# A change to a kernel

A Trainium2 kernel in Tile. Each change is traced through the code before it is run; then its result is given, and at the end why.

## The inputs

From the reference program:

~~~python
D_MODEL = 1024
BATCH = 1
SEQ = 256
DEPTH = 2
N_MIXERS = 2
N_ATTN_LAYERS = (DEPTH + 1) // 2
N_CONV_LAYERS = DEPTH // 2
RMS_EPS = 1e-6
HEAD_DIM = 64
N_Q_HEADS = D_MODEL // HEAD_DIM
N_KV_HEADS = 4
GROUP = N_Q_HEADS // N_KV_HEADS
WINDOW = 128
ROT_DIM = HEAD_DIM // 4
ROPE_THETA = 500000.0
QKV_DIM = (N_Q_HEADS + 2 * N_KV_HEADS) * HEAD_DIM
NEG_INF = -1e30
CONV_WIDTH = 3
PEER_HEADS = 8
N_KEYS = 128
N_EXPERTS = N_KEYS * N_KEYS
PEER_TOPK = 16
QUERY_DIM = 256
QUERY_HALF = QUERY_DIM // 2
TOKEN_BLOCK = 128
DEPTH_2 = 1
A_HEADS = 8
A_HEAD_DIM = 64
A_WIDTH = A_HEADS * A_HEAD_DIM
MOBA_BLOCK = 256
MOBA_TOPK = 3
MOBA_Q_CHUNK = 32
B_HEADS = 8
B_NOPE = 64
B_ROPE = 32
B_V = 64
B_WIDTH = B_HEADS * B_V
Q_LORA = 256
KV_LORA = 128
MLA_Q_BLOCK = 128
PEER_NKEYS = 128
PEER_EXPERTS = PEER_NKEYS * PEER_NKEYS
PEER_HALF = 128
PEER_QDIM = 2 * PEER_HALF
PEER_TOKEN_CHUNK = 128
ROPE_THETA_2 = 10000.0
IN_TOTAL = 3 * A_WIDTH + Q_LORA + KV_LORA + B_ROPE + 2 * D_MODEL
def setup_inputs(seed=0):
    out = dict(first_inputs(seed))
    for name, value in second_inputs(seed + 1).items():
        if name != "x":
            out[name + "_2"] = value
    return out
def setup_inputs(seed=0):
    import zlib
    import numpy as np
    out = dict(_drawn_inputs(seed))
    spreads = {}
    factors = {'norm_ffn': 3.209,
     'attn_q_norm': 3.907,
     'attn_k_norm': 3.449,
     'attn_sinks': 3.59,
     'mix_norm_g_2': 8.0,
     'q_norm_g_2': 8.0,
     'kv_norm_g_2': 8.0,
     'ffn_norm_g_2': 44.783,
     'final_norm_g_2': 7.45}
    for name, (base, spread) in spreads.items():
        noise = np.random.default_rng([zlib.crc32(name.encode()), seed]).standard_normal(out[name].shape)
        drawn = base * np.exp(spread * noise) if base else spread * noise
        out[name] = __import__('jax').numpy.asarray(drawn.astype(out[name].dtype))
    for name, factor in factors.items():
        out[name] = (out[name] * factor).astype(out[name].dtype)
    return out
~~~

## The kernel

This version passes the check below. Parts that the changes do not touch are left out, as marked.

~~~python
import itertools
import math
from contextlib import ExitStack
import numpy as np
import concourse.bass as bass
import concourse.tile as tile
from concourse import mybir
from concourse._compat import with_exitstack
F32 = mybir.dt.float32
F32R = mybir.dt.float32r
F16 = mybir.dt.float16
B16 = mybir.dt.bfloat16
I32 = mybir.dt.int32
U32 = mybir.dt.uint32
AF = mybir.ActivationFunctionType
ALU = mybir.AluOpType
AX = mybir.AxisListType
P = 128
S = 256
NTB = 2
D = 1024
KT = D // P
EPS = 1e-6
NEG = -1e30
CH = 1024
BIG = 4096
NH0, NKV0, HD = 16, 4, 64
ROT = 16
PH = 8
TOPK = 16
NKEY = 128
NQ = 8
JQ = NKEY // NQ
GSC = 2.0 ** 15
CONSTS = [("ident", P), ("cos0", NTB * ROT // 2), ("sin0", NTB * ROT // 2),
# ... lines 36 to 39 left out
OFF = {}
# ... lines 41 to 44 left out
NCONST = _o
TWO_PI_PARTS = []
# ... lines 47 to 53 left out
class Side:
    def __init__(self, k):
        self.k = k
        self.q = []
        self.debt = 0.0
    def add(self, cost, fn, search=False):
        self.q.append((cost, fn, search))
    def searching(self):
        return all(s for _, _, s in self.q[:2])
    def pump(self, budget):
        self.debt += budget
        with self.k.tc.issue_after(self.k.behind):
            while self.q and self.debt > 0:
                c, fn, _ = self.q.pop(0)
                fn()
                self.debt -= c
        if not self.q:
            self.debt = min(self.debt, 0.0)
    def spread(self, n):
        self.pump(sum(c for c, _, _ in self.q) / n)
    def flush(self):
        for _, fn, _ in self.q:
            fn()
        self.q = []
        self.debt = 0.0
class K:
    def __init__(self, ctx, tc):
        self.tc, self.nc = tc, tc.nc
        nc = self.nc
        pool = lambda name, bufs, **kw: ctx.enter_context(tc.tile_pool(name=name, bufs=bufs, **kw))
        self.one = pool("one", 1)
        self.raw = pool("raw", 5)
        self.spl = pool("spl", 5)
        self.quad = pool("quad", 1)
        self.big = pool("big", 3)
        self.w = pool("w", 2)
        self.sm = pool("sm", 24)
        self.ps_y = pool("ps_y", 4, space=bass.MemoryType.PSUM)
        self.ps_a = pool("ps_a", 2, space=bass.MemoryType.PSUM)
        self.ps_g = pool("ps_g", 2, space=bass.MemoryType.PSUM)
        self.n = 0
        self.behind = None
    def name(self, s):
        self.n += 1
        return f"{s}_{self.n}"
    def psy(self):
        return self.ps_y.tile([P, 512], F32, tag="y", name=self.name("psy"))
    def psa(self):
        return self.ps_a.tile([P, 512], F32, tag="a", name=self.name("psa"))
    def psg(self):
        return self.ps_g.tile([P, 512], F32, tag="g", name=self.name("psg"))
    def bigt(self, dt=F32):
        return self.big.tile([P, BIG], dt, tag="big", name=self.name("big"))
    def quadt(self):
        t = self.quad.tile([P, 4, BIG], F32, tag="quad", name=self.name("quad"))
        return [t[:, n] for n in range(4)], t
    def new_ring(self):
        self.ring, self.at = self.bigt(), 0
    def tmp(self):
        self.at = (self.at + 1) % 7
        return self.ring[:, self.at * 512:(self.at + 1) * 512]
    def bigr(self):
        t = self.bigt(F32R).rearrange("p (i k t) -> p i k t", i=2, t=S)
        return t[:, 0], t[:, 1]
    def wt(self):
        return self.w.tile([P, 512], F32, tag="wf", name=self.name("w"))
    def small(self, n, dt=F32):
        return self.sm.tile([P, 16], dt, tag="small", name=self.name("small"))[:, :n]
    def setup(self, consts, x, stage):
        nc = self.nc
        self.c = self.one.tile([P, NCONST], F32, tag="c", name="consts")
        a = OFF["g_mix0"][0] + 6 * KT
        nc.sync.dma_start(self.c[:, :a], consts[:, :a])
        self.ident = self.cv("ident")
        self.x = self.one.tile([P, NTB, D], F32, tag="x", name="x_sb")
        self.junk = self.one.tile([P, 512], F16, tag="junk", name="junk")
        self.ones = self.one.tile([P, P], F32, tag="ones", name="ones")
# ... lines 131 to 139 left out
            for n in range(2):
                self.norm_part(4 * n, 4)
        self.iota = self.one.tile([P, NKEY, 2], F16, tag="iota", name="iota")
        self.iota16 = self.one.tile([P, 16, 16], F16, tag="iota16", name="iota16")
    def masks_tile(self):
        self.masks = self.one.tile([P, 5 * P], B16, tag="masks", name="masks")
    def iotas(self, iot, masks):
        nc = self.nc
        for a, b in ((0, 512), (512, 640)):
            t = self.wt()
            nc.sync.dma_start(t[:, :b - a], masks[:, a:b])
            nc.vector.tensor_copy(self.masks[:, a:b], t[:, :b - a])
        t = self.wt()
        nc.sync.dma_start(t, iot)
        nc.vector.tensor_copy(self.iota.rearrange("p a b -> p (a b)"), t[:, :256])
        nc.vector.tensor_copy(self.iota16.rearrange("p a b -> p (a b)"), t[:, 256:])
    def cv(self, name):
        a, b = OFF[name]
        return self.c[:, a:b]
    def stream(self, src, n=CH, pool_l=False):
        nc = self.nc
        raw = self.raw.tile([P, CH], F32, tag="raw", name=self.name("raw"))[:, :n]
        nc.sync.dma_start(raw, src)
        h = self.spl.tile([P, CH], F32R, tag="h", name=self.name("h"))[:, :n]
        l = self.spl.tile([P, CH], F32R, tag="l", name=self.name("l"))[:, :n]
        nc.scalar.activation(h, raw, AF.Copy)
        eng = nc.gpsimd if pool_l else nc.vector
        ins = eng.tensor_sub(l, raw, h.bitcast(F32))
        if not pool_l:
            self.behind = ins.ins
        return h, l
    def new_squares(self):
        self.ss = self.small(2 * 4).rearrange("p (b n) -> p b n", b=NTB)
        self.nsq = 0
    def square(self, tb, n, xs):
        self.nsq = max(self.nsq, n + 1)
        self.nc.scalar.activation(self.junk[:, :xs.shape[-1]], xs, AF.Square,
                                  accum_out=self.ss[:, tb, n:n + 1])
    def squares(self):
        for n in range(2):
            for tb in range(NTB):
                self.square(tb, n, self.x[:, tb, n * 512:(n + 1) * 512])
    def rsqrt(self, v, n):
# ... lines 183 to 188 left out
        for _ in range(3):
# ... lines 190 to 199 left out
        return y
    def rstd(self, ss, width):
        ms = self.small(ss.shape[-1])
        self.nc.vector.tensor_scalar(ms, ss, 1.0 / width, EPS, op0=ALU.mult, op1=ALU.add)
        return self.rsqrt(ms, ss.shape[-1])
    def x_rstd(self):
        nc = self.nc
        ss = self.small(NTB)
        if self.nsq == 2:
            nc.vector.tensor_add(ss[:, :, None], self.ss[:, :, 0:1], self.ss[:, :, 1:2])
        else:
            nc.vector.tensor_reduce(ss, self.ss, axis=AX.X, op=ALU.add)
        return self.rstd(ss, D)
    def rms_scale(self, src, xn, width):
        nc = self.nc
        ss = self.small(NTB)
        nc.scalar.activation(xn[:, 0], src[:, 0], AF.Square, accum_out=ss[:, 0:1])
        nc.vector.scalar_tensor_tensor(xn[:, 1], src[:, 1], 1.0, src[:, 1], op0=ALU.mult,
                                       op1=ALU.mult, accum_out=ss[:, 1:2])
        r = self.rstd(ss, width)
        nc.scalar.activation(xn[:, 0], src[:, 0], AF.Identity, scale=r[:, 0:1])
        nc.vector.tensor_scalar_mul(xn[:, 1], src[:, 1], r[:, 1:2])
    def transpose_split(self, src, gain, kt, h, l, bank=None):
        nc = self.nc
        for k0 in range(0, kt, 2):
            nk = min(2, kt - k0)
            ps = (bank or self.psg)()
            p3 = ps.rearrange("p (k t) -> p k t", k=2)
            for k in range(nk):
                for tb in range(NTB):
                    o, a = p3[:, k, tb * P:(tb + 1) * P], src[:, tb, (k0 + k) * P:(k0 + k + 1) * P]
                    nc.tensor.transpose(o, a, self.ident)
            if gain is None:
                nc.scalar.activation(h[:, k0:k0 + nk], p3[:, :nk], AF.Copy)
                nc.vector.tensor_sub(l[:, k0:k0 + nk], p3[:, :nk], h[:, k0:k0 + nk].bitcast(F32))
            else:
                for k in range(nk):
                    g = gain[:, k0 + k:k0 + k + 1]
                    nc.scalar.activation(h[:, k0 + k], p3[:, k], AF.Identity, scale=g)
                    nc.vector.scalar_tensor_tensor(l[:, k0 + k], p3[:, k], g,
                                                   h[:, k0 + k].bitcast(F32),
                                                   op0=ALU.mult, op1=ALU.subtract)
    def hT_tiles(self):
        self.hT2 = self.one.tile([P, 2, KT, S], F32R, tag="hT", name=self.name("hT"))
        return self.hT2[:, 0], self.hT2[:, 1]
    GAINS = {"m0": "g_mix0", "p0": "g_ffn0", "m1": "g_mix1", "p1": "g_ffn1", "m2": "g_mix2",
             "p2": "g_ffn2"}
    def open_norm(self, stage):
        self.nt = None
        self.new_squares()
        if stage in self.GAINS:
            hl = self.bigr() if stage[0] == "p" else self.hT_tiles()
            self.nt = (self.cv(self.GAINS[stage]),) + tuple(hl)
    def norm_part(self, k0, nk, bank=None):
        if self.nt:
            g, h, l = self.nt
            self.transpose_split(self.x[:, :, k0 * P:(k0 + nk) * P], g[:, k0:k0 + nk], nk,
                                 h[:, k0:k0 + nk], l[:, k0:k0 + nk], bank)
    def normed(self):
        return self.nt[1:], self.x_rstd()
    def row(self, r, out):
        nc = self.nc
        t = self.wt()
        ps = self.psg()
        for tb in range(NTB):
            d = t[:, tb * P:(tb + 1) * P]
            nc.vector.tensor_scalar_mul(d, self.ident, r[:, tb:tb + 1])
            nc.tensor.matmul(ps[:, tb * P:(tb + 1) * P], self.ones, d, start=True, stop=True)
        nc.scalar.activation(out, ps[:, :S], AF.Copy)
    def p1(self, hT, W, n0, ps, tb, ks=None, first=True, last=True, outer=False):
        nc = self.nc
        hh, hl = hT
        ks = range(len(W)) if ks is None else ks
        parts = ((hh, 0), (hh, 1), (hl, 0))
        if outer:
            seq = [(x, part, k) for x, part in parts for k in ks]
        else:
            seq = [(x, part, k) for k in ks for x, part in parts]
        for n, (x, part, k) in enumerate(seq):
            nc.tensor.matmul(ps, x[:, k, tb * P:(tb + 1) * P], W[k][part][:, n0:n0 + 256],
                             start=first and n == 0, stop=last and n == len(seq) - 1)
    def p2(self, hT, W, n0, ps):
        nc = self.nc
        hh, hl = hT
        kt = len(W)
        for k, (wh, wl) in enumerate(W):
            a, b = wh[:, n0:n0 + P], wl[:, n0:n0 + P]
            nc.tensor.matmul(ps, a, hh[:, k, :], start=k == 0, stop=False)
            nc.tensor.matmul(ps, a, hl[:, k, :], start=False, stop=False)
            nc.tensor.matmul(ps, b, hh[:, k, :], start=False, stop=k == kt - 1)
    def load(self, parts, w, pool_l=False):
        out = []
        for src in parts:
            n = src.shape[-1]
            h, l = self.stream(src, n, pool_l)
            out += [(h[:, i:i + w], l[:, i:i + w]) for i in range(0, n, w)]
        return out
    def proj1(self, hT, src, pool_l=(False, False), outer=False):
        W = self.load([src[0]], 256, pool_l[0]) + self.load([src[1]], 256, pool_l[1])
        p3 = self.psa().rearrange("p (b n) -> p b n", b=NTB)
        for tb in range(NTB):
            self.p1(hT, W, 0, p3[:, tb], tb, outer=outer)
        return p3
    def proj2(self, hT, src, c, pool_l=(False, False)):
        p3 = self.psa().rearrange("p (k t) -> p k t", k=2)
        for n in range(2):
            self.p2(hT, self.load([src[2 * c + n]], P, pool_l[n]), 0, p3[:, n])
        return p3
    def out_early(self, yT, w, c, kt, bank):
        W = []
        for n in range((kt + 3) // 4):
            W += self.load([w[c][n]], 256)
        ps = [bank()[:, :256] for _ in range(NTB)]
        for tb in range(NTB):
            self.p1(yT, W, 0, ps[tb], tb, range(kt), True, False)
        return W, ps, kt
    def out_more(self, yT, w, c, e, kt):
        W, ps, k0 = e
        for n in range(len(W) // 4, (kt + 3) // 4):
            W += self.load([w[c][n]], 256)
        for tb in range(NTB):
            self.p1(yT, W, 0, ps[tb], tb, range(k0, kt), False, False)
        return W, ps, kt
    def add_out(self, yT, w, nxt, scale=None, early=()):
        nc = self.nc
        self.open_norm(nxt)
        for c in range(D // 256):
            if c < len(early):
                W, ps, kt = early[c]
                for n in range(len(W) // 4, 2):
                    W += self.load([w[c][n]], 256)
                for tb in range(NTB):
                    self.p1(yT, W, 0, ps[tb], tb, range(kt, KT), False, True)
            else:
                p3 = self.proj1(yT, w[c])
                ps = [p3[:, tb] for tb in range(NTB)]
            xs = self.x[:, :, c * 256:(c + 1) * 256]
            for tb in range(NTB):
                if scale is None:
                    nc.vector.tensor_add(xs[:, tb], ps[tb], xs[:, tb])
                else:
                    nc.vector.scalar_tensor_tensor(xs[:, tb], ps[tb], scale[:, tb:tb + 1],
                                                   xs[:, tb], op0=ALU.mult, op1=ALU.add)
            self.norm_part(2 * c, 2)
            for tb in range(NTB):
                self.square(tb, c, xs[:, tb])
    def rope(self, dst, src, cos, sin, half, nh):
# ... lines 347 to 353 left out
        sb = sin[:, :, None, :].to_broadcast([P, NTB, nh, half])
# ... lines 355 to 360 left out
        nc.vector.tensor_add(dst[:, :, :, half:2 * half], dst[:, :, :, half:2 * half], uv)
    def attn_pair(self, qT, kT, v, s, scale, sink, y):
        nc = self.nc
        s3 = s.rearrange("p (h n) -> p h n", h=2)
        scs = []
        for i in range(2):
            sc = self.psy()
            nc.tensor.matmul(sc[:, 0:P], qT[i][:, 0:P], kT[i][:, 0:P], start=True, stop=True)
            nc.tensor.matmul(sc[:, P:3 * P], qT[i][:, P:S], kT[i], start=True, stop=True)
            scs.append(sc)
        for i in range(2):
            for a, b, sc, mk in scale(i):
                nc.vector.scalar_tensor_tensor(s3[:, i, a:b], scs[i][:, a:b], sc, mk,
                                               op0=ALU.mult, op1=ALU.add)
        m = self.small(4).rearrange("p (b h) -> p b h", b=NTB)
        nc.vector.tensor_reduce(m[:, 0], s3[:, :, 0:P], axis=AX.X, op=ALU.max)
        nc.vector.tensor_reduce(m[:, 1], s3[:, :, P:3 * P], axis=AX.X, op=ALU.max)
        if sink is not None:
            sb = sink[:, None, :].to_broadcast([P, NTB, 2])
            nc.vector.tensor_max(m, m, sb)
        nm = self.small(4).rearrange("p (b h) -> p b h", b=NTB)
        nc.vector.tensor_scalar_mul(nm, m, -1.0)
        den = self.small(4).rearrange("p (b h) -> p b h", b=NTB)
        for i in range(2):
            nc.scalar.activation(s3[:, i, 0:P], s3[:, i, 0:P], AF.Exp, bias=nm[:, 0, i:i + 1],
                                 accum_out=den[:, 0, i:i + 1])
            nc.scalar.activation(s3[:, i, P:3 * P], s3[:, i, P:3 * P], AF.Exp,
                                 bias=nm[:, 1, i:i + 1], accum_out=den[:, 1, i:i + 1])
        e = None
        if sink is not None:
            e = self.small(4).rearrange("p (b h) -> p b h", b=NTB)
            nc.vector.tensor_add(e, nm, sb)
            nc.scalar.activation(e, e, AF.Exp)
        return lambda: self.attn_out(s3, v, den, e, y)
    def attn_out(self, s3, v, den, e, y):
        nc = self.nc
        if e is not None:
            nc.vector.tensor_add(den, den, e)
        rd = self.small(4).rearrange("p (b h) -> p b h", b=NTB)
        nc.vector.reciprocal(rd, den)
        pTs = []
        for i in range(2):
            pt = self.psy()
            for n in range(3):
                nc.tensor.transpose(pt[:, n * P:(n + 1) * P], s3[:, i, n * P:(n + 1) * P],
                                    self.ident)
            pT = self.tmp()
            nc.scalar.activation(pT[:, :3 * P], pt[:, :3 * P], AF.Copy)
            pTs.append(pT)
        pv = self.psg()[:, :4 * HD].rearrange("p (b h d) -> p b h d", b=NTB, h=2)
        for i in range(2):
            pT = pTs[i]
            nc.tensor.matmul(pv[:, 0, i], pT[:, 0:P], v[i](0), start=True, stop=True)
            nc.tensor.matmul(pv[:, 1, i], pT[:, P:2 * P], v[i](0), start=True, stop=False)
            nc.tensor.matmul(pv[:, 1, i], pT[:, 2 * P:3 * P], v[i](1), start=False, stop=True)
        nc.vector.tensor_mul(y, pv, rd[:, :, :, None].to_broadcast([P, NTB, 2, HD]))
    def mix0(self, w_qkv, w_o, nxt, tables):
        nc = self.nc
        b0, b1, b2, b3 = self.quadt()[0]
        yh, yl = self.bigr()
        self.new_ring()
        hT = self.nt[1:]
        W4 = []
        for n in range(2):
            for k in (2 * n, 2 * n + 1):
                self.norm_part(2 * k, 2, (self.psg, self.psa)[k % 2])
            W4 += self.load([w_qkv[4][n]], 256)
        self.squares()
        rx = self.x_rstd()
        self.masks_tile()
        own, band = self.masks[:, 2 * P:3 * P], self.masks[:, :2 * P]
        qkv = b0[:, :NTB * 1536].rearrange("p (b n) -> p b n", b=NTB)
        rq = b0[:, 3072:3072 + 32].rearrange("p (c b h) -> p c b h", c=4, b=NTB)
        qT = b1[:, :2048].rearrange("p (h t) -> p h t", t=S)
        kT = b1[:, 2048:3072].rearrange("p (h t) -> p h t", t=S)
        kd = b1[:, 3072:4096].rearrange("p (b g r d) -> p b g r d", b=NTB, g=4, r=2)
        ss = [b2[:, i * 768:(i + 1) * 768] for i in range(5)]
        y = b3[:, :2048].rearrange("p (b n) -> p b n", b=NTB)
        cos = self.cv("cos0").rearrange("p (b d) -> p b d", b=NTB)
        sin = self.cv("sin0").rearrange("p (b d) -> p b d", b=NTB)
        def head_norm(c, gain, p3):
            v = qkv[:, :, c * 256:(c + 1) * 256]
            v4 = v.rearrange("p b (h d) -> p b h d", d=HD)
            sq = self.tmp()
            for tb in range(NTB):
                s = sq[:, tb * 256:(tb + 1) * 256]
                nc.scalar.activation(s, p3[tb], AF.Square, scale=rx[:, tb:tb + 1])
                nc.vector.scalar_tensor_tensor(v4[:, tb], p3[tb].rearrange("p (h d) -> p h d", d=HD),
                                               rx[:, tb:tb + 1],
                                               gain[:, None, :].to_broadcast([P, 4, HD]),
                                               op0=ALU.mult, op1=ALU.mult)
            self.rope(v4, v4, cos, sin, ROT // 2, 4)
            ms = self.small(8)
            nc.vector.tensor_reduce(ms, sq.rearrange("p (g d) -> p g d", d=HD), axis=AX.X,
                                    op=ALU.add)
            r = self.rstd(ms, HD).rearrange("p (b h) -> p b h", b=NTB)
            return v4, r
        def attn(hp):
            g = hp // 2
            qs = [qT[i * HD:(i + 1) * HD, hp, :] for i in range(2)]
            ks = [kT[i * HD:(i + 1) * HD, g, :] for i in range(2)]
            vf = lambda kb: qkv[:, kb, 1280 + g * HD:1280 + (g + 1) * HD]
            r = lambda tb, i: rq[:, g, tb, (2 * hp + i) % 4:(2 * hp + i) % 4 + 1]
            return self.attn_pair(qs, ks, [vf, vf], ss[hp % 5],
                           lambda i: [(0, P, r(0, i), own), (P, 3 * P, r(1, i), band)],
                           self.cv("sink")[:, 2 * hp:2 * hp + 2],
                           y[:, :, hp * P:(hp + 1) * P].rearrange("p b (h d) -> p b h d", h=2))
        def outs(p):
            hp, fn = p
            fn()
            if hp % 2:
                k = slice(hp - 1, hp + 1)
                self.transpose_split(y[:, :, (hp - 1) * P:(hp + 1) * P], None, 2, yh[:, k], yl[:, k])
        def norm(c, p3):
            if c == 4:
                v4, r = head_norm(c, self.cv("kg"), p3)
                rb = r[:, :, :, None].to_broadcast([P, NTB, 4, HD])
                nc.vector.tensor_mul(kd[:, :, :, 0, :], v4, rb)
                nc.scalar.activation(kd[:, :, :, 1, :], kd[:, :, :, 0, :], AF.Copy)
            elif c == 5:
                for tb in range(NTB):
                    nc.scalar.activation(qkv[:, tb, c * 256:(c + 1) * 256], p3[tb],
                                         AF.Identity, scale=rx[:, tb:tb + 1])
            else:
                _, r = head_norm(c, self.cv("qg"), p3)
                nc.vector.tensor_scalar_mul(rq[:, c], r, 1.0 / math.sqrt(HD))
        def turn(c):
            if c == 5:
                return
            for i in range(2 if c == 4 else 1):
                ps = self.psg()
                p3 = ps.rearrange("p (g t) -> p g t", g=2)
                for g in range(2):
                    for tb in range(NTB):
                        if c == 4:
                            src = kd[:, tb, 2 * i + g].rearrange("p r d -> p (r d)")
                        else:
                            a = c * 256 + g * P
                            src = qkv[:, tb, a:a + P]
                        nc.tensor.transpose(p3[:, g, tb * P:(tb + 1) * P], src, self.ident)
                dst = kT[:, 2 * i:2 * i + 2] if c == 4 else qT[:, 2 * c:2 * c + 2]
                nc.scalar.activation(dst, p3, AF.Copy)
        pend, prev = [], None
        for c in (4, 0, 5, 1, 2, 3, None):
            if c == 4:
                p3 = [self.psy()[:, :256] for _ in range(NTB)]
                seq = [(x, part, tb, k) for kk in (range(4), range(4, KT))
                       for x, part in ((hT[0], 0), (hT[1], 0), (hT[0], 1))
                       for tb in range(NTB) for k in kk]
                for x, part, tb, k in seq:
                    nc.tensor.matmul(p3[tb], x[:, k, tb * P:(tb + 1) * P], W4[k][part],
                                     start=x is hT[0] and part == 0 and k == 0,
                                     stop=part == 1 and k == KT - 1)
            elif c is not None:
                p3 = self.proj1(hT, w_qkv[c], (False, False), True)
                if c == 0:
                    tables()
                p3 = [p3[:, tb] for tb in range(NTB)]
            if c is not None:
                norm(c, p3)
            if prev is not None:
                turn(prev)
            if prev not in (None, 4, 5):
                for hp in (2 * prev, 2 * prev + 1):
                    pend.append((hp, attn(hp)))
                    if len(pend) > 2:
                        outs(pend.pop(0))
            prev = c
            if c == 3:
                early = [self.out_early((yh, yl), w_o, 0, 4, self.psa)]
        early = [self.out_more((yh, yl), w_o, 0, early[0], 6),
                 self.out_early((yh, yl), w_o, 1, 4, self.psy)]
        for p in pend:
            outs(p)
        self.add_out((yh, yl), w_o, nxt, None, early)
    def mix1(self, w_in, w_out, nxt):
        nc = self.nc
        b0, b1 = self.quadt()[0][:2]
        yh, yl = self.bigr()
        hT, rx = self.normed()
        r2 = b0[:, :S]
        self.row(rx, r2)
        nc.vector.tensor_mul(r2, r2, r2)
        zz = b1[:, :KT * (S + 2)].rearrange("p (k t) -> p k t", k=KT)
        cs = [b0[:, 2048 + i * 512:2560 + i * 512].rearrange("p (k t) -> p k t", k=2)
              for i in range(2)]
        ts = [b0[:, 3072 + i * S:3072 + (i + 1) * S] for i in range(4)]
        cw = self.cv("convw").rearrange("p (j k) -> p j k", j=3)
        nc.vector.memset(zz[:, :, 0:2], 0.0)
        for i in range(4):
            pc = self.proj2(hT, w_in, 4 + i)
            nc.vector.tensor_mul(cs[i % 2], pc, r2[:, None, :].to_broadcast([P, 2, S]))
            pu = self.proj2(hT, w_in, 8 + i)
            nc.vector.tensor_mul(zz[:, 2 * i:2 * i + 2, 2:], pu, cs[i % 2])
            tt = []
            for n in range(2):
                k = 2 * i + n
                t = ts[(2 * i + n) % 4]
                nc.vector.tensor_scalar_mul(t, zz[:, k, 0:S], cw[:, 0, k:k + 1])
                nc.vector.scalar_tensor_tensor(t, zz[:, k, 1:S + 1], cw[:, 1, k:k + 1], t,
                                               op0=ALU.mult, op1=ALU.add)
                nc.vector.scalar_tensor_tensor(t, zz[:, k, 2:S + 2], cw[:, 2, k:k + 1], t,
                                               op0=ALU.mult, op1=ALU.add)
                tt.append(t)
            pb = self.proj2(hT, w_in, i)
            for n in range(2):
                k = 2 * i + n
                nc.vector.tensor_mul(tt[n], pb[:, n], tt[n])
                nc.scalar.activation(yh[:, k], tt[n], AF.Copy)
                nc.vector.tensor_sub(yl[:, k], tt[n], yh[:, k].bitcast(F32))
        self.add_out((yh, yl), w_out, nxt, rx)
    def rope_tables(self, pos_d):
        tab = self.one.tile([P, 2, NTB, 48], F32, tag="tab", name="ropetab")
        self.tab = tab
        return [(2.0, lambda: self.rope_angles(pos_d, tab)), (5.0, lambda: None),
                (0.1, lambda: self.rope_sines(tab))]
    def rope_angles(self, pos_d, tab):
# ... lines 578 to 584 left out
        ang, q, r = t[:, :n], t[:, n:2 * n], t[:, 2 * n:3 * n]
        fr = self.cv("freq")
        for tb in range(NTB):
            nc.vector.tensor_scalar_mul(ang[:, tb * 48:(tb + 1) * 48], fr, pf[:, tb:tb + 1])
# ... lines 589 to 594 left out
        c, s = (tab[:, i].rearrange("p b d -> p (b d)") for i in range(2))
        nc.vector.tensor_scalar(s, r, 3.1415925, -3.1415925, op0=ALU.min, op1=ALU.max)
        nc.vector.scalar_tensor_tensor(c, s, -1.0, s, op0=ALU.mult, op1=ALU.max)
        nc.vector.tensor_scalar(c, c, -1.0, 0.5 * math.pi, op0=ALU.mult, op1=ALU.add)
    def rope_sines(self, tab):
        t = tab.rearrange("p i b d -> p (i b d)")
        self.nc.scalar.activation(t, t, AF.Sin)
    def mix2(self, w_in, w_gate, w_qup, w_kvup, w_ba, w_bb, w_out, nxt):
        nc = self.nc
        mask = self.masks[:, 2 * P:]
        (b0, b1, b2, b3), _ = self.quadt()
        b4 = self.bigt()
        rr = self.bigt(F32R)
        self.new_ring()
        tab = self.tab
        cosA, sinA = tab[:, 0, :, 0:32], tab[:, 1, :, 0:32]
# ... lines 611 to 616 left out
        yah, yal, ybh, ybl = (r3(rr[:, i * 1024:(i + 1) * 1024]) for i in range(4))
        hT, rx = self.normed()
        rrow = self.ring[:, 3584:3840]
        self.row(rx, rrow)
# ... lines 621 to 623 left out
        ss = [b2[:, 2048 + i * 768:2816 + i * 768] for i in range(2)]
# ... lines 625 to 628 left out
        def pj(c):
            p3 = self.proj1(hT, w_in[c])
            for tb in range(NTB):
                nc.scalar.activation(proj[:, tb, c * 256:(c + 1) * 256], p3[:, tb], AF.Identity,
                                     scale=rx[:, tb:tb + 1])
        def up(W, hTn, n, dst):
            for n0 in range(0, n, 256):
                p3 = self.psa().rearrange("p (b n) -> p b n", b=NTB)
                for tb in range(NTB):
                    self.p1(hTn, W, n0, p3[:, tb], tb)
                nc.scalar.activation(dst[:, :, n0:n0 + 256], p3, AF.Copy)
# ... lines 640 to 658 left out
        for hp in range(4):
# ... lines 660 to 674 left out
        def gate(c):
            p3 = self.proj2(hT, w_gate, c)
            nc.vector.tensor_mul(p3, p3, rrow[:, None, :].to_broadcast([P, 2, S]))
            g = ga if c < 4 else gb
            k = 2 * (c % 4)
            nc.scalar.activation(g[:, k:k + 2], p3, AF.Tanh, scale=0.5)
        pend = []
        for hp in range(4):
# ... lines 683 to 699 left out
        for hp in range(4):
# ... lines 701 to 732 left out
    def peer(self, w_q, keys_d, u_d, v_d, nxt, extra=None):
# ... lines 734 to 744 left out
        hT = hh, hl = self.hT_tiles()
        hT2 = self.hT2
        side = Side(self)
        T = lambda n: self.one.tile([P, S], F16, tag=n, name=self.name(n))
        i1T, i2T = T("i1T"), T("i2T")
        gT2 = self.one.tile([P, S // 2, 2, 2], F16, tag="gT", name=self.name("gT"))
        gT = [gT2[:, :, k] for k in range(2)]
        rrow = self.one.tile([P, S], F32, tag="rrow", name=self.name("rrow"))
        self.row(rx, rrow)
        def rescale(k):
            t = self.wt().rearrange("p (k t) -> p k t", k=2)
            nc.gpsimd.tensor_add(t, hq[0][:, k:k + 2].bitcast(F32), hq[1][:, k:k + 2].bitcast(F32))
            nc.vector.tensor_mul(t, t, rrow[:, None, :].to_broadcast([P, 2, S]))
            nc.scalar.activation(hh[:, k:k + 2], t, AF.Copy)
            nc.vector.tensor_sub(hl[:, k:k + 2], t, hh[:, k:k + 2].bitcast(F32))
        def top16(src, v, ix):
            nc.vector.max(v[:, 0:8], src)
            nc.vector.max_index(ix[:, 0:8], v[:, 0:8], src)
            nc.vector.match_replace(src, v[:, 0:8], src, -3.0e38)
            nc.vector.max(v[:, 8:16], src)
            nc.vector.max_index(ix[:, 8:16], v[:, 8:16], src)
        def stage1(h, tb, q):
            top16(sv[:, h, tb, q], val[:, tb, h, q], idx[:, tb, h, q])
        cand = pa[:, 0:1024].rearrange("p (g n) -> p g n", n=64)
        v3 = [val[:, :, :, q].rearrange("p b h n -> p (b h) n") for q in range(2)]
        def cands():
            for o, a0, na, nb in ((0, 0, 1, 16), (16, 1, 3, 8), (40, 4, 4, 4), (56, 8, 8, 1)):
                c = cand[:, :, o:o + na * nb].rearrange("p g (a b) -> p g a b", b=nb)
                sh = [P, 16, na, nb]
                nc.vector.tensor_add(c, v3[0][:, :, a0:a0 + na, None].to_broadcast(sh),
                                     v3[1][:, :, None, 0:nb].to_broadcast(sh))
        def stage2(g):
            top16(cand[:, g], best[:, g // PH, g % PH], pos[:, g // PH, g % PH])
        pab = [pa[:, 1024:1280], pa[:, 1280:1536]]
        pf, t1, t2, t3 = (pa[:, 1536 + n * S:1536 + (n + 1) * S] for n in range(4))
        def decode0():
            pu = pos.rearrange("p b h n -> p (b h n)")
            a = pab[0]
            nc.vector.tensor_copy(pf, pu)
            for t, op, n in ((t1, ALU.logical_shift_right, 3), (t2, ALU.logical_shift_right, 2)):
                nc.vector.tensor_scalar(t.bitcast(U32), pu, n, None, op0=op)
            nc.vector.tensor_scalar(a, t1.bitcast(U32), -1.0, 0.0, op0=ALU.add, op1=ALU.max)
            nc.vector.tensor_copy(t3, t2.bitcast(U32))
            nc.vector.scalar_tensor_tensor(a, t3, -6.0, a, op0=ALU.add, op1=ALU.max)
            nc.vector.scalar_tensor_tensor(a, pf, -48.0, a, op0=ALU.add, op1=ALU.max)
        def decode1():
            pu = pos.rearrange("p b h n -> p (b h n)")
            nc.vector.tensor_scalar(t3.bitcast(U32), pu, 7, None, op0=ALU.bitwise_and)
            nc.vector.tensor_copy(t1, t3.bitcast(U32))
            nc.vector.tensor_scalar(t3.bitcast(U32), pu, 3, None, op0=ALU.bitwise_and)
            nc.vector.tensor_copy(t2, t3.bitcast(U32))
        def decode2():
            b = pab[1]
            nc.vector.tensor_sub(t3, pf, t1)
            nc.vector.scalar_tensor_tensor(t3, pf, 16.0, t3, op0=ALU.is_ge, op1=ALU.mult)
            nc.vector.tensor_sub(b, pf, t3)
            nc.vector.tensor_sub(t3, t1, t2)
            nc.vector.scalar_tensor_tensor(t3, pf, 40.0, t3, op0=ALU.is_ge, op1=ALU.mult)
            nc.vector.tensor_sub(b, b, t3)
            nc.vector.scalar_tensor_tensor(t3, pf, 56.0, t2, op0=ALU.is_ge, op1=ALU.mult)
            nc.vector.tensor_sub(b, b, t3)
        abb = pa[:, 1536:1664].bitcast(F16).rearrange("p (g s) -> p g s", s=16)
        ixb = pa[:, 1664:1920].bitcast(F16).rearrange("p (g a r) -> p g a r", a=16, r=2)
        def lookup_in(q):
            nc.vector.tensor_copy(abb.rearrange("p g s -> p (g s)"), pab[q])
            nc.vector.tensor_copy(ixb.rearrange("p (b h) a r -> p b h a r", b=NTB),
                                  idx[:, :, :, q, :, None].to_broadcast([P, NTB, PH, 16, 2]))
# ... lines 812 to 828 left out
        def gsub():
            top = self.small(16)
            nc.vector.tensor_copy(top[:, :, None], b3[:, :, 0:1])
            nc.vector.tensor_sub(b3, b3, top[:, :, None].to_broadcast([P, 16, 16]))
        def gexp():
            nc.scalar.activation(bf, bf, AF.Exp)
        def gnorm():
            sm = self.small(16)
            nc.vector.tensor_reduce(sm, b3, axis=AX.X, op=ALU.add)
            rc = self.small(16)
            nc.vector.reciprocal(rc, sm)
            nc.vector.tensor_mul(b3, b3, rc[:, :, None].to_broadcast([P, 16, 16]))
        def tposes():
# ... lines 842 to 852 left out
            nc.vector.tensor_sub(gT[1], r, gT[0])
        def scores(h, qT):
            ps = self.psg().rearrange("p (b q n) -> p b q n", b=NTB, q=2)
            for q in range(2):
                for tb in range(NTB):
                    nc.tensor.matmul(ps[:, tb, q], qT[:, q * S + tb * P:q * S + (tb + 1) * P],
                                     keys[:, 2 * h + q], start=True, stop=True)
            for tb in range(NTB):
                nc.scalar.activation(sv[:, h, tb], ps[:, tb], AF.Identity, scale=rx[:, tb:tb + 1])
            for tb in range(NTB):
                for q in range(2):
                    side.add(1.6, lambda tb=tb, q=q: stage1(h, tb, q), True)
# ... lines 865 to 900 left out
        def ggroup(hf, tg):
            r8 = lambda a: a[:, tg * 8:tg * 8 + 8].rearrange("p (r s) -> p r s", s=2)[:, :, None, :]
            E1 = self.w.tile([P, 4, NKEY, 2], F16, tag="wf", name=self.name("E1"))
            E2 = self.w.tile([P, 4, 64, 2], F16, tag="E2", name=self.name("E2"))
# ... lines 905 to 909 left out
            Eg = self.w.tile([P, 4, 2, 64, 2], F16, tag="Eg", name=self.name("Eg"))
# ... lines 911 to 914 left out
            G = self.psg()
# ... lines 916 to 927 left out
        def both(W, ps):
            for k, (a, b) in enumerate(W):
                two = [(ps, a, hT2[:, :, k, :]), (ps[:, :S], b, hh[:, k, :])]
                if k == KT - 1:
                    two.reverse()
                for n, (o, w, x) in enumerate(two):
                    nc.tensor.matmul(o, w, x, start=k == 0 and n == 0, stop=k == KT - 1 and n == 1)
        def a_phase(q, pump, lpool, banks):
# ... lines 936 to 940 left out
            for jj in range(0, JQ, 2):
# ... lines 942 to 944 left out
                for j in range(2):
                    uh, ul = self.stream(u_d[q * JQ + jj + j], pool_l=lpool(jj + j))
                    W = [(uh[:, k * P:(k + 1) * P], ul[:, k * P:(k + 1) * P]) for k in range(KT)]
# ... lines 948 to 964 left out
        def v_load(q, jj, lpool):
            vh, vl = self.stream(v_d[q * JQ + jj], pool_l=lpool(jj))
            wc = gA[q][:, jj]
            wh = self.w.tile([P, S], F32R, tag="wh", name=self.name("wh"), bufs=3)
            wl = self.w.tile([P, S], F32R, tag="wl", name=self.name("wl"), bufs=3)
            nc.scalar.activation(wh, wc, AF.Copy)
            nc.vector.tensor_sub(wl, wc, wh.bitcast(F32))
            return (wh, vh), (wh, vl), (wl, vh)
        def v_mult(prods, tb, ns, first, last):
            for i, (a, b) in enumerate(prods):
                for n in ns:
                    nc.tensor.matmul(ys[tb][n], a[:, tb * P:(tb + 1) * P],
                                     b[:, n * 512:(n + 1) * 512],
                                     start=first and i == 0, stop=last and i == 2)
# ... lines 979 to 1024 left out
        for tb, d in parts:
            nc.gpsimd.tensor_mul(xg[:, tb, d], self.x[:, tb, d], fg[:, d])
        r = self.x_rstd()
        for i, (tb, d) in enumerate(parts):
# ... lines 1029 to 1033 left out
@with_exitstack
def kernel_body(ctx: ExitStack, tc: tile.TileContext, a: dict, out: bass.AP,
                           stages=("m0", "p0", "m1", "p1", "m2", "p2", "f")):
    k = K(ctx, tc)
# ... lines 1038 to 1044 left out
        for _, fn in k.rope_tables(a["pos"]):
            fn()
    for i, s in enumerate(stages):
        nxt = (stages + (None,))[i + 1]
# ... lines 1049 to 1062 left out
        for tb in range(NTB):
            nc.sync.dma_start(out[0, tb * P:(tb + 1) * P, :], k.x[:, tb])
def _wl(w, cw):
    kk, n = w.shape
    kt = kk // P
    return np.ascontiguousarray(w.reshape(kt, P, n // cw, cw).transpose(2, 1, 0, 3)
                                .reshape(n // cw, P, kt * cw))
def _prep(i):
# ... lines 1071 to 1073 left out
    col = lambda g: g.reshape(-1, P).T
    pos = np.arange(S, dtype=f)
    frq = lambda th, d: (th ** (-np.arange(0, d, 2) / d)).astype(f)
    fr0 = frq(500000.0, ROT)
    ang = (pos[:, None] * fr0[None, :]).astype(f).astype(np.float64)
    tb8 = lambda t: t.astype(f).reshape(NTB, P, -1).transpose(1, 0, 2).reshape(P, -1)
    c = {
        "ident": np.eye(P, dtype=f), "cos0": tb8(np.cos(ang)), "sin0": tb8(np.sin(ang)),
        "freq": bc(np.concatenate([frq(10000.0, 64), frq(10000.0, 32)])),
        "g_mix0": col(i["norm_mix"][0]), "g_mix1": col(i["norm_mix"][1]),
        "g_ffn0": col(i["norm_ffn"][0]), "g_ffn1": col(i["norm_ffn"][1]),
        "g_mix2": col(i["mix_norm_g_2"][0]), "g_ffn2": col(i["ffn_norm_g_2"][0]),
        "qg": bc(i["attn_q_norm"][0]), "kg": bc(i["attn_k_norm"][0]),
        "sink": bc(i["attn_sinks"][0]),
        "convw": i["conv_w"][0].reshape(3, KT, P).transpose(2, 0, 1).reshape(P, -1),
        "g_cq": col(i["q_norm_g_2"][0]), "g_ckv": col(i["kv_norm_g_2"][0]),
    }
    a = {"x": i["x"], "consts": np.concatenate([c[n] for n, _ in CONSTS], axis=1)}
    q, k = np.arange(P)[:, None], np.arange(P)[None, :]
    own = np.where(k <= q, f(0), f(NEG))
    a["masks"] = np.concatenate([np.where(k > q, f(0), f(NEG)), own, own, np.zeros((P, P), f),
                                 own], axis=1)
    a["iota"] = np.array(bc(np.concatenate([np.repeat(np.arange(NKEY, dtype=f), 2),
                                            np.repeat(np.arange(16, dtype=f), 16)])))
    half = lambda t: t.reshape(-1, P, 2, CH).transpose(0, 2, 1, 3)
    a["w_qkv"] = half(_wl(i["attn_w_qkv"][0], 256))
    a["w_o"] = half(_wl(i["attn_w_o"][0], 256))
    a["conv_in"] = _wl(i["conv_w_in"][0], 128)
    a["conv_out"] = half(_wl(i["conv_w_out"][0], 256))
    w = i["w_in_2"][0]
    a["w_in"] = half(_wl(np.concatenate([w[:, :1952], np.zeros((D, 96), f)], axis=1), 256))
    a["w_gate"] = _wl(w[:, 1952:], 128)
    a["w_qup"] = i["w_q_up_2"][0].reshape(2, P, 768)
# ... lines 1107 to 1109 left out
    a["w_out"] = half(_wl(i["w_out_2"][0], 256))
    a["pos"] = np.ascontiguousarray(i["positions_2"][0].reshape(NTB, P).T)
    a["fgain"] = np.array(bc(i["final_norm_g_2"]))
    sub = [i["peer_sub_keys"][0], i["peer_sub_keys"][1],
           np.stack([i["peer_sub_keys_1_2"][0], i["peer_sub_keys_2_2"][0]], axis=1)]
    us = [i["peer_u"][0], i["peer_u"][1], i["peer_expert_u_2"][0]]
    vs = [i["peer_v"][0], i["peer_v"][1], i["peer_expert_v_2"][0]]
    qs = [i["peer_w_query"][0], i["peer_w_query"][1], i["w_peer_query_2"][0]]
# ... lines 1118 to 1125 left out
def kernel(**inputs):
# ... lines 1127 to 1130 left out
    for name, a in _prep(inputs).items():
        a = np.ascontiguousarray(a)
        arrays[f"in_{name}_dram"] = a
        args[name] = nc.dram_tensor(f"in_{name}_dram", a.shape, mybir.dt.from_np(a.dtype),
                                    kind="ExternalInput").ap()
    out = nc.dram_tensor("out_0_dram", (1, S, D), F32, kind="ExternalOutput").ap()
# ... lines 1137 to 1141 left out
~~~

## The check

Each version is built for the chip and then run in the instruction-level simulator with its race detector on. The run must end, and the outputs must be finite and agree with the reference within bounds. A version can fail by a data race, a semaphore race, a deadlock, NaN or inf, wrong values, a read of memory that it has not written, or a refusal by the build. The simulator fills memory that was never written with NaN and refuses most reads of bytes that still belong to an earlier tile. Tile gives a tile its slot at its first write; tiles of one tag take their slots in the order in which the code first writes them, while other ready work may be reordered; a deadlock over slots is found when the kernel is built.

## Change 1, to the kernel above

~~~diff
--- before.py
+++ after.py
@@ -87,7 +87,7 @@
         self.quad = pool("quad", 1)
         self.big = pool("big", 3)
         self.w = pool("w", 2)
-        self.sm = pool("sm", 24)
+        self.sm = pool("sm", 20)
         self.ps_y = pool("ps_y", 4, space=bass.MemoryType.PSUM)
         self.ps_a = pool("ps_a", 2, space=bass.MemoryType.PSUM)
         self.ps_g = pool("ps_g", 2, space=bass.MemoryType.PSUM)
@@ -143,6 +143,8 @@
         self.iota16 = self.one.tile([P, 16, 16], F16, tag="iota16", name="iota16")
     def masks_tile(self):
         self.masks = self.one.tile([P, 5 * P], B16, tag="masks", name="masks")
+        self.identb = self.one.tile([P, P], B16, tag="identb", name="identb")
+        self.nc.vector.tensor_copy(self.identb, self.ident)
     def iotas(self, iot, masks):
         nc = self.nc
         for a, b in ((0, 512), (512, 640)):
@@ -392,7 +394,37 @@
             nc.vector.tensor_add(e, nm, sb)
             nc.scalar.activation(e, e, AF.Exp)
         return lambda: self.attn_out(s3, v, den, e, y)
-    def attn_out(self, s3, v, den, e, y):
+    def attn_masked(self, qT, kT, v, s, r, sink, y, banks):
+        nc = self.nc
+        mask = self.masks[:, 2 * P:]
+        s3 = s.rearrange("p (h n) -> p h n", h=2)
+        scs = []
+        for i in range(2):
+            sc = banks[0]()
+            nc.tensor.matmul(sc[:, 0:P], qT[i][:, 0:P], kT[i][:, 0:P], start=True, stop=False)
+            nc.tensor.matmul(sc[:, 0:P], self.identb, mask[:, 0:P], start=False, stop=True)
+            nc.tensor.matmul(sc[:, P:3 * P], qT[i][:, P:S], kT[i], start=True, stop=False)
+            nc.tensor.matmul(sc[:, P:3 * P], self.identb, mask[:, P:3 * P], start=False, stop=True)
+            scs.append(sc)
+        m = self.small(4).rearrange("p (b h) -> p b h", b=NTB)
+        for i in range(2):
+            nc.vector.tensor_reduce(m[:, 0, i:i + 1], scs[i][:, 0:P], axis=AX.X, op=ALU.max)
+            nc.vector.tensor_reduce(m[:, 1, i:i + 1], scs[i][:, P:3 * P], axis=AX.X, op=ALU.max)
+        nc.vector.tensor_mul(m, m, r)
+        sb = sink[:, None, :].to_broadcast([P, NTB, 2])
+        nc.vector.tensor_max(m, m, sb)
+        nm = self.small(4).rearrange("p (b h) -> p b h", b=NTB)
+        nc.vector.tensor_scalar_mul(nm, m, -1.0)
+        den = self.small(4).rearrange("p (b h) -> p b h", b=NTB)
+        for i in range(2):
+            for b, c in ((0, slice(0, P)), (1, slice(P, 3 * P))):
+                nc.scalar.activation(s3[:, i, c], scs[i][:, c], AF.Exp, bias=nm[:, b, i:i + 1],
+                                     scale=r[:, b, i:i + 1], accum_out=den[:, b, i:i + 1])
+        e = self.small(4).rearrange("p (b h) -> p b h", b=NTB)
+        nc.vector.tensor_add(e, nm, sb)
+        nc.scalar.activation(e, e, AF.Exp)
+        return lambda: self.attn_out(s3, v, den, e, y, banks[1], banks[2])
+    def attn_out(self, s3, v, den, e, y, bank=None, bank2=None):
         nc = self.nc
         if e is not None:
             nc.vector.tensor_add(den, den, e)
@@ -400,14 +432,14 @@
         nc.vector.reciprocal(rd, den)
         pTs = []
         for i in range(2):
-            pt = self.psy()
+            pt = (bank or self.psy)()
             for n in range(3):
                 nc.tensor.transpose(pt[:, n * P:(n + 1) * P], s3[:, i, n * P:(n + 1) * P],
                                     self.ident)
             pT = self.tmp()
             nc.scalar.activation(pT[:, :3 * P], pt[:, :3 * P], AF.Copy)
             pTs.append(pT)
-        pv = self.psg()[:, :4 * HD].rearrange("p (b h d) -> p b h d", b=NTB, h=2)
+        pv = (bank2 or self.psg)()[:, :4 * HD].rearrange("p (b h d) -> p b h d", b=NTB, h=2)
         for i in range(2):
             pT = pTs[i]
             nc.tensor.matmul(pv[:, 0, i], pT[:, 0:P], v[i](0), start=True, stop=True)
@@ -428,7 +460,6 @@
         self.squares()
         rx = self.x_rstd()
         self.masks_tile()
-        own, band = self.masks[:, 2 * P:3 * P], self.masks[:, :2 * P]
         qkv = b0[:, :NTB * 1536].rearrange("p (b n) -> p b n", b=NTB)
         rq = b0[:, 3072:3072 + 32].rearrange("p (c b h) -> p c b h", c=4, b=NTB)
         qT = b1[:, :2048].rearrange("p (h t) -> p h t", t=S)
@@ -460,17 +491,16 @@
             qs = [qT[i * HD:(i + 1) * HD, hp, :] for i in range(2)]
             ks = [kT[i * HD:(i + 1) * HD, g, :] for i in range(2)]
             vf = lambda kb: qkv[:, kb, 1280 + g * HD:1280 + (g + 1) * HD]
-            r = lambda tb, i: rq[:, g, tb, (2 * hp + i) % 4:(2 * hp + i) % 4 + 1]
-            return self.attn_pair(qs, ks, [vf, vf], ss[hp % 5],
-                           lambda i: [(0, P, r(0, i), own), (P, 3 * P, r(1, i), band)],
-                           self.cv("sink")[:, 2 * hp:2 * hp + 2],
-                           y[:, :, hp * P:(hp + 1) * P].rearrange("p b (h d) -> p b h d", h=2))
-        def outs(p):
-            hp, fn = p
-            fn()
-            if hp % 2:
-                k = slice(hp - 1, hp + 1)
-                self.transpose_split(y[:, :, (hp - 1) * P:(hp + 1) * P], None, 2, yh[:, k], yl[:, k])
+            r = rq[:, g, :, 2 * (hp % 2):2 * (hp % 2) + 2]
+            done[hp] = self.attn_masked(qs, ks, [vf, vf], ss[hp % 5], r,
+                                        self.cv("sink")[:, 2 * hp:2 * hp + 2],
+                                        y[:, :, hp * P:(hp + 1) * P]
+                                        .rearrange("p b (h d) -> p b h d", h=2),
+                                        (self.psy, self.psg, self.psa))
+        done = {}
+        def turn_y(hp):
+            k = slice(hp, hp + 2)
+            self.transpose_split(y[:, :, hp * P:(hp + 2) * P], None, 2, yh[:, k], yl[:, k])
         def norm(c, p3):
             if c == 4:
                 v4, r = head_norm(c, self.cv("kg"), p3)
@@ -500,39 +530,74 @@
                         nc.tensor.transpose(p3[:, g, tb * P:(tb + 1) * P], src, self.ident)
                 dst = kT[:, 2 * i:2 * i + 2] if c == 4 else qT[:, 2 * c:2 * c + 2]
                 nc.scalar.activation(dst, p3, AF.Copy)
-        pend, prev = [], None
-        for c in (4, 0, 5, 1, 2, 3, None):
-            if c == 4:
-                p3 = [self.psy()[:, :256] for _ in range(NTB)]
-                seq = [(x, part, tb, k) for kk in (range(4), range(4, KT))
-                       for x, part in ((hT[0], 0), (hT[1], 0), (hT[0], 1))
-                       for tb in range(NTB) for k in kk]
-                for x, part, tb, k in seq:
-                    nc.tensor.matmul(p3[tb], x[:, k, tb * P:(tb + 1) * P], W4[k][part],
-                                     start=x is hT[0] and part == 0 and k == 0,
-                                     stop=part == 1 and k == KT - 1)
-            elif c is not None:
-                p3 = self.proj1(hT, w_qkv[c], (False, False), True)
-                if c == 0:
-                    tables()
-                p3 = [p3[:, tb] for tb in range(NTB)]
-            if c is not None:
-                norm(c, p3)
-            if prev is not None:
-                turn(prev)
-            if prev not in (None, 4, 5):
-                for hp in (2 * prev, 2 * prev + 1):
-                    pend.append((hp, attn(hp)))
-                    if len(pend) > 2:
-                        outs(pend.pop(0))
-            prev = c
-            if c == 3:
-                early = [self.out_early((yh, yl), w_o, 0, 4, self.psa)]
-        early = [self.out_more((yh, yl), w_o, 0, early[0], 6),
-                 self.out_early((yh, yl), w_o, 1, 4, self.psy)]
-        for p in pend:
-            outs(p)
-        self.add_out((yh, yl), w_o, nxt, None, early)
+        p3 = [self.psy()[:, :256] for _ in range(NTB)]
+        seq = [(x, part, tb, k) for kk in (range(4), range(4, KT))
+               for x, part in ((hT[0], 0), (hT[1], 0), (hT[0], 1))
+               for tb in range(NTB) for k in kk]
+        for x, part, tb, k in seq:
+            nc.tensor.matmul(p3[tb], x[:, k, tb * P:(tb + 1) * P], W4[k][part],
+                             start=x is hT[0] and part == 0 and k == 0,
+                             stop=part == 1 and k == KT - 1)
+        norm(4, p3)
+        def chunk(c):
+            W = self.load([w_qkv[c][0]], 256) + self.load([w_qkv[c][1]], 256)
+            p3 = self.psa().rearrange("p (b n) -> p b n", b=NTB)
+            for tb in range(NTB):
+                self.p1(hT, W, 0, p3[:, tb], tb, outer=True)
+                yield
+            norm(c, [p3[:, tb] for tb in range(NTB)])
+            yield
+        def early(c, bank):
+            self.early.append(self.out_early((yh, yl), w_o, c, 4, bank))
+        def more(c, kt):
+            self.early[c] = self.out_more((yh, yl), w_o, c, self.early[c], kt)
+        self.early = []
+        whole = lambda c: list(chunk(c))
+        whole(0)
+        tables()
+        turn(4)
+        whole(5)
+        turn(0)
+        attn(0)
+        q = chunk(1)
+        next(q)
+        attn(1)
+        next(q)
+        done[0]()
+        next(q)
+        q = chunk(2)
+        next(q)
+        done[1]()
+        turn(1)
+        attn(2)
+        next(q)
+        turn_y(0)
+        attn(3)
+        next(q)
+        q = chunk(3)
+        done[2]()
+        next(q)
+        turn(2)
+        attn(4)
+        done[3]()
+        next(q)
+        attn(5)
+        turn_y(2)
+        next(q)
+        done[4]()
+        early(0, self.psa)
+        turn(3)
+        attn(6)
+        done[5]()
+        attn(7)
+        turn_y(4)
+        early(1, self.psy)
+        done[6]()
+        more(0, 6)
+        done[7]()
+        more(1, 6)
+        turn_y(6)
+        self.add_out((yh, yl), w_o, nxt, None, self.early)
     def mix1(self, w_in, w_out, nxt):
         nc = self.nc
         b0, b1 = self.quadt()[0][:2]
@@ -601,7 +666,7 @@
         self.nc.scalar.activation(t, t, AF.Sin)
     def mix2(self, w_in, w_gate, w_qup, w_kvup, w_ba, w_bb, w_out, nxt):
         nc = self.nc
-        mask = self.masks[:, 2 * P:]
+        mask = self.masks[:, :3 * P]
         (b0, b1, b2, b3), _ = self.quadt()
         b4 = self.bigt()
         rr = self.bigt(F32R)
@@ -1091,7 +1156,7 @@
     a = {"x": i["x"], "consts": np.concatenate([c[n] for n, _ in CONSTS], axis=1)}
     q, k = np.arange(P)[:, None], np.arange(P)[None, :]
     own = np.where(k <= q, f(0), f(NEG))
-    a["masks"] = np.concatenate([np.where(k > q, f(0), f(NEG)), own, own, np.zeros((P, P), f),
+    a["masks"] = np.concatenate([own, np.zeros((P, P), f), own, np.where(k > q, f(0), f(NEG)),
                                  own], axis=1)
     a["iota"] = np.array(bc(np.concatenate([np.repeat(np.arange(NKEY, dtype=f), 2),
                                             np.repeat(np.arange(16, dtype=f), 16)])))
~~~

### Trace

1. The hunks, in the diff's order.
   - `pool("sm", 20)`: tag "small" goes from 24 slots to 20.
   - `masks_tile`: new tile `identb` [128,128] bf16 in pool "one", copied from `self.ident`.
   - New `attn_masked`: the mask is added in PSUM by a matmul, the max and Exp read PSUM, and `r` is the Exp scale.
   - `attn_out` takes `bank` and `bank2` for `pt` and `pv`, with psy and psg as defaults.
   - `mix0`: `own, band` is dropped, `attn` stores closures in `done`, and `turn_y` replaces `outs`.
   - The `mix0` loop becomes a written-out schedule with the generator `chunk`, `early` and `more`.
   - `mix2` mask is now `self.masks[:, :3 * P]`, and `_prep` reorders `masks`.

2. Space. `identb` needs 128 x 2 = 256 bytes per partition. Four small slots of 16 x 4 = 64 bytes are given up, which is 256 bytes. The sum is unchanged.

3. Does the mask layout still match both readers? The new array is own, zeros, own, band, own. `mix0` reads `masks[:, 2 * P:]`, so columns 0:128 are own and 128:384 are band then own, matching the old `own` and `band`. `mix2` reads `[:3P]` = own, zeros, own; the old `[2P:]` held own, zeros, own. Both agree.

4. Are `masks` and `identb` written before use? `identb` is copied in `masks_tile()`, after `self.ident` was loaded in `setup`. `masks` is written by `iotas`; its caller is not printed, but `tables()` still runs after chunk 0 and now before `attn(0)`, as it formerly preceded the first attention.

5. Is the accumulation in one bank sound? For sc: q·k over 0:128 with start, the mask over 0:128 without start, then q·k over 128:384 with start, and its mask. The second start clears the written-bits of the whole bank, but the first group has already ended, and the Trainium skill's PSUM page says only bits are cleared, not data. The mask product is `identb.T @ mask` = mask, because the identity is exact in bf16. Both operands of that matmul are bf16 in SBUF. The K=64 and K=128 writes to one bank share array rows, and matmuls finish in program order by the TensorE page.

6. Does the arithmetic hold? `rq` is indexed (c, b, h) with 4, 2, 4. For hp=0, r is chunk 0, heads 0:2; for hp=3, chunk 1, heads 2:4; for hp=7, chunk 3, heads 2:4. The old `(2 * hp + i) % 4` gives the same. r is an rstd over 8, so it is positive, and max then multiply equals multiply then max. A masked entry is about r x -1e30, finite, and its Exp is 0. The sink is joined after scaling, as before.

7. Generator trips. `chunk` yields three times: after tb 0, after tb 1, after `norm`. Chunk 1 gets its three `next` calls before `turn(1)`; chunk 2 gets three before `turn(2)`; chunk 3 gets three before `turn(3)`. No `next` runs past the last yield. Score buffers `ss[hp % 5]`: `attn(5)` reuses ss[0] after `done[0]`, and `attn(7)` reuses ss[2] after `done[2]`.

8. PSUM tags. psy has 4 slots, psa 2, psg 2. The call passes `(self.psy, self.psg, self.psa)`, so sc takes psy, `pt` takes psg and `pv` takes psa. First trip: `attn(0)` takes two psy; chunk 1 holds one psa; `done[0]` takes the other psa for `pv`, which `tensor_mul(y, pv, ...)` releases. Middle trip: chunk 2 holds one psa while `done[1]` uses the second. These fit.

9. Does the tail still fit in psa? After chunk 3's `norm` and `done[4]()`, the code runs `early(0, self.psa)`. `out_early` does `ps = [bank()[:, :256] for _ in range(NTB)]`, two separate psa tiles, so both slots are taken once chunk 3's tile and `done[4]`'s `pv` are read out. Its matmuls use `last=False`; the tiles stay open. Their last users are `more(0, 6)` and then `add_out`, where c=0 runs `self.p1(yT, W, 0, ps[tb], tb, range(kt, KT), False, True)` and `tensor_add` reads `ps[tb]`.

10. What comes between? `turn(3)` and `attn(6)`, then `done[5]()`, whose line `pv = (bank2 or self.psg)()[:, :4 * HD]` asks psa for a third tile. Could an early tile be freed first? It is released only after all its accessors. `more(0, 6)` reads yh at k = 4 and 5, written by `turn_y(4)`, which reads y for hp 4 and 5, and y for hp 5 is written from this very `pv`. `add_out` further needs `turn_y(6)`. So `pv` of `done[5]` waits for a psa slot, the slot waits for `add_out`, and `add_out` waits for `pv`. The cycle is closed.

11. Could reordering save it, with `pv` taking its slot before the early tiles? Tiles of one tag are first written in code order, and both early tiles come before that `pv`. No order escapes. The removed code avoided this: `attn_out` then used psy for `pt` and psg for `pv`, leaving psa to the early pair once the last projection was done.

12. Remaining places. `early(1, self.psy)` takes two psy slots while `attn(6)` and `attn(7)` need two each, released after their Exps; psg serves `pt` and `transpose_split`, all short-lived. For "small", rx and the pending den and e pairs are few against 20; the lines of `rsqrt`, `mix2` and part of `peer` are left out, so no full count is possible.

13. Weighing. Masks, arithmetic, accumulation and space close. The psa cycle of steps 9 to 11 holds on every schedule, and an over-held slot is found when the kernel is built, before any value is computed. The forecast is a deadlock over the slots of tag "a" at `done[5]()`.

Verdict before the run: it deadlocks (chance of passing: 3 in 100).

### Result

The version deadlocked.

~~~text
DeadlockException: Deadlock detected!
Tile psa_164_1081 (needed by I-1082, InstMatmult from kernel.py::445) is waiting for a slot of tag 'a' of pool 'ps_a' (bufs=2); all of that tag's slots are held by psa_152_1009, psa_153_1010.
Tile h_208_1374 (needed by I-1376, InstActivation from kernel.py::167) is waiting for a slot of tag 'h' of pool 'spl' (bufs=5); all of that tag's slots are held by h_182_1178, h_189_1217, h_197_1294, h_200_1300, h_205_1368.
Tile raw_245_1625 (needed by I-1626, InstDMACopy from kernel.py::164) is waiting for a slot of tag 'raw' of pool 'raw' (bufs=5); all of that tag's slots are held by raw_207_1372, raw_227_1477, raw_230_1507, raw_235_1540, raw_239_1582.
If the tiles on a line above must be live at the same time, raise bufs= for their tag or give some of them another tag.
  line 1202, in kernel: with tile.TileContext(nc) as tc:
~~~

## Trying a fix

Steps 9 to 11 found it: psa_164_1081, awaited at line 445, is the pv of done[5], and psa_152_1009 and psa_153_1010 are the early pair. Pairs 5, 6 and 7 need another tag; psg, used by the removed code, holds no open sum.

~~~diff
--- before.py
+++ after.py
@@ -497,5 +497,5 @@
                                         y[:, :, hp * P:(hp + 1) * P]
                                         .rearrange("p b (h d) -> p b h d", h=2),
-                                        (self.psy, self.psg, self.psa))
+                                        (self.psy, self.psg, self.psa if hp < 5 else self.psg))
         done = {}
         def turn_y(hp):
~~~

After early(0, self.psa), no tile of tag "a" is requested until add_out has read the early pair. In pairs 5 to 7, two pt and one pv share two psg slots; each pt is freed by its copy to pT, which precedes pv in the code, so no wait points forward. The weights that `more` loads hold two of five h slots until `add_out`. The unprinted uses of the 20 small slots and the values remain the risk. Chance of passing: 85 in 100.

The patched version passed the check.

The run confirms that no deadlock is left and that the values agree; the patched version was not run on a chip. The patch cures the fault and keeps the change, but pairs 5 to 7 give up the separation of `pv` from `pt`: their `pv` now shares psg with `pt` and the other transposes. "Pairs 5, 6 and 7 need another tag" is too strong: `early(0, self.psa)` could move behind `done[7]()`, provided that `early(1, self.psy)` and `more(0, 6)` move behind it too, because `early` appends to `self.early` and `more` indexes that list; no run tested this.

## Why change 1 failed

The rule, from the message and Tile's slot order: tiles of one tag that must be live together cannot exceed `bufs`, and a tile cannot wait for a slot whose release depends on that same tile. Before the change `attn_out` took `pv` from psg throughout, so an early pair with open sums in psa met no later request for its tag until `add_out` had read it.

On a chip. The build stops while the instructions are being ordered, so no program exists and nothing reaches a chip.

The trace in hindsight. Steps 9 to 11 decided it, and they hold. Step 4 rested on an unprinted caller of `iotas`, and step 12 left the "small" count open because lines are left out. The patched version, which keeps 20 slots, the reordered masks and the mask matmuls, settles those doubts for the check; what a chip does with the two matmul groups in one bank is not run.

To carry over. When tiles of any pool, such as open PSUM sums, hold all the slots of a tag for long, list every later first write of the same tag until they are released, and check whether their release depends on one of those tiles.
